# A change to a kernel

A Trainium2 kernel in Tile. Each change is traced through the code before it is run; then its result is given, and at the end why.

## The inputs

From the reference program:

~~~python
D_MODEL = 1024
BATCH = 1
SEQ = 2048
DEPTH = 1
GLA_HEADS = 4
GLA_DK = 64
GLA_DV = 128
GLA_QK_WIDTH = GLA_HEADS * GLA_DK
GLA_WIDTH = GLA_HEADS * GLA_DV
GATE_RANK = 16
GATE_NORMALIZER = 16.0
CHUNK = 64
CONV_WIDTH = D_MODEL // 2
CONV_GROUPS = 8
CONV_K = 3
MIX_WIDTH = GLA_WIDTH + CONV_WIDTH
D_FF = int(math.ceil(8 * D_MODEL / 3 / 256) * 256)
NORM_EPS = 1e-6
COL_Q = GLA_QK_WIDTH
COL_K = GLA_QK_WIDTH
COL_V = GLA_WIDTH
COL_G = GLA_WIDTH
COL_A = GATE_RANK
COL_CB = CONV_WIDTH
COL_CC = CONV_WIDTH
COL_CH = CONV_WIDTH
IN_COLS = COL_Q + COL_K + COL_V + COL_G + COL_A + COL_CB + COL_CC + COL_CH
kernel_name = "hymba_gla_shortconv_block"
_drawn_inputs = setup_inputs
def setup_inputs(seed: int = 0) -> dict:
    key = jax.random.key(seed)
    ks = jax.random.split(key, 16)
    f32 = jnp.float32
    n = lambda k, shape, scale: (jax.random.normal(k, shape, f32) * scale)
    return {
        "x": n(ks[0], (BATCH, SEQ, D_MODEL), 1.0),
        "norm1_g": 1.0 + n(ks[1], (DEPTH, D_MODEL), 0.02),
        "w_in": n(ks[2], (DEPTH, D_MODEL, IN_COLS), D_MODEL ** -0.5),
        "w_gate_up": n(ks[3], (DEPTH, GATE_RANK, GLA_QK_WIDTH), GATE_RANK ** -0.5),
        "b_gate": n(ks[4], (DEPTH, GLA_QK_WIDTH), 0.01),
        "gla_norm_g": 1.0 + n(ks[5], (DEPTH, GLA_DV), 0.02),
        "conv_w": n(ks[6], (DEPTH, CONV_K, CONV_WIDTH), CONV_K ** -0.5),
        "w_out": n(ks[7], (DEPTH, MIX_WIDTH, D_MODEL), MIX_WIDTH ** -0.5),
        "norm2_g": 1.0 + n(ks[8], (DEPTH, D_MODEL), 0.02),
        "w_ffn_gate": n(ks[9], (DEPTH, D_MODEL, D_FF), D_MODEL ** -0.5),
        "w_ffn_up": n(ks[10], (DEPTH, D_MODEL, D_FF), D_MODEL ** -0.5),
        "w_ffn_down": n(ks[11], (DEPTH, D_FF, D_MODEL), D_FF ** -0.5),
        "norm_f_g": 1.0 + n(ks[12], (D_MODEL,), 0.02),
    }
def setup_inputs(seed=0):
    import zlib
    import numpy as np
    out = dict(_drawn_inputs(seed))
    spreads = {}
    factors = {'b_gate': 8.0, 'gla_norm_g': 6.834, 'norm2_g': 4.98, 'norm_f_g': 2.887}
    for name, (base, spread) in spreads.items():
        noise = np.random.default_rng([zlib.crc32(name.encode()), seed]).standard_normal(out[name].shape)
        drawn = base * np.exp(spread * noise) if base else spread * noise
        out[name] = __import__('jax').numpy.asarray(drawn.astype(out[name].dtype))
    for name, factor in factors.items():
        out[name] = (out[name] * factor).astype(out[name].dtype)
    return out
~~~

## The kernel

This version passes the check below. Parts that the changes do not touch are left out, as marked.

~~~python
from contextlib import ExitStack
from collections import deque
from itertools import chain
import concourse.bass as bass
import concourse.tile as tile
from concourse import mybir
from concourse._compat import with_exitstack
from concourse.masks import make_identity
F32 = mybir.dt.float32
F32R = mybir.dt.float32r
U32 = mybir.dt.uint32
AF = mybir.ActivationFunctionType
ALU = mybir.AluOpType
PSUM = bass.MemoryType.PSUM
DRAM = bass.MemoryType.DRAM
P = 128
D = 1024
SEQ = 2048
PB = 512
NB = SEQ // PB
KD = D // P
PT = PB // P
HEADS = 4
DFF = 2816
NF = DFF // P
GROUPS = (0, 2, 5, 8)
LAST_GROUP = GROUPS[-1]
EARLY = 7
EPS = 1e-6
PRODUCTS = [
    ("A11", "B11"), ("S1", "T1"), ("S2", "T2"), ("A12", "B21"),
    ("S3", "T3"), ("S4", "B22"), ("A22", "T4"),
]
LATER = ("B21", "T3", "B22", "T4")
WHOLE = ("T3", "B22", "T4")
C_G1, C_G2, C_GF, C_BG, C_GN, C_CW = 0, 8, 16, 24, 26, 27
N_SMALL = 39
@with_exitstack
def tile_hymba_block(ctx, tc, x, xt, win, wa, wgu, wout, wffn, wdown, wdown_first, small, out):
    nc = tc.nc
    act, dve, pool, pe = nc.scalar, nc.vector, nc.gpsimd, nc.tensor
    def pool_of(name, bufs, **kw):
        return ctx.enter_context(tc.tile_pool(name=name, bufs=bufs, **kw))
    const = pool_of("const", 1)
    opp = pool_of("opp", 28)
    rawp = pool_of("rawp", 2)
    wqp = pool_of("wqp", 4)
    tp = pool_of("tp", 9)
    tiny = pool_of("tiny", 2)
    ps = pool_of("ps", 8, space=PSUM)
    dram = pool_of("dram", 1, space=DRAM)
    mixing = ExitStack()
    mixer = mixing.enter_context(tc.tile_pool(name="mixer", bufs=1))
    mtiny = mixing.enter_context(tc.tile_pool(name="mtiny", bufs=2))
    bx = [mixing.enter_context(tc.tile_pool(name="bx", bufs=11)), None]
    ident = mixer.tile([P, P], F32, name="ident")
    make_identity(nc, ident)
    ones = const.tile([P, P], F32, name="ones")
    dve.memset(ones[:], 1.0)
    mask = mixer.tile([P, 2, P], F32, name="mask")
    dve.memset(mask[:], 1.0)
    pool.affine_select(
        out=mask[:], in_=mask[:], compare_op=ALU.is_ge, fill=0.0, base=0,
        pattern=[[0, 2], [1, P]], channel_multiplier=-1,
    )
    one_t = ones[:, 0:1]
    eps = const.tile([P, 1], F32, name="eps")
    dve.memset(eps[:], EPS)
    sml = const.tile([P, N_SMALL], F32, name="sml")
    nc.sync.dma_start(sml[:], small)
    wgu_sb = mixer.tile([64, 256], F32, name="wgu_sb")
    wa_sb = mixer.tile([P, 23 * 32], F32R, name="wa_sb")
    dve.memset(wa_sb[:].bitcast(F32), 0.0)
    scores = mixer.tile([P, HEADS, P], F32, name="scores")
    dve.memset(scores[:], 0.0)
    carry = mixer.tile([P, HEADS, P], F32, name="carry")
    dve.memset(carry[:], 0.0)
    state = [mixer.tile([P, P], F32, name=f"state{i}") for i in range(2)]
    halo = mixer.tile([P, 4, 2], F32, name="halo")
    dve.memset(halo[:], 0.0)
    def scratch(name, n):
        return [
            [dram.tile([P, PB], F32, name=f"{name}{b}_{i}") for i in range(n)] for b in range(NB)
        ]
    s_kq, s_d, s_v, s_g = scratch("sk", 4), scratch("sd", 2), scratch("sv", 4), scratch("sg", 4)
    s_x1 = scratch("sx", KD)
    s_mix = [[dram.tile([P, 2, PB], F32, name=f"sm{b}_{k}") for k in range(4)] for b in range(NB)]
    s_gla = [dram.tile([P, HEADS, 2, PB], F32, name=f"sgla{b}") for b in range(NB)]
    s_act = [
        [
            {
                n: dram.tile([P, 2, PB], F32, name=f"sa{half}_{m}_{n}")
                for n in ("B11", "B12", "B21", "B22", "T1", "T2", "T3", "T4")
            }
            for m in range(NF // 2)
        ]
        for half in range(2)
    ]
    s_h2 = {n: [dram.tile([P, PB], F32, name=f"sf{n}_{k}") for k in range(4)] for n in LATER}
    def made_ahead(name, whole):
        return dram.tile([P, PB] if whole else [P, 2, PB], F32, name=name)
    s_h2p = {
        n: [made_ahead(f"sh{n}_{k}", True) for k in range(4)] for _, n in PRODUCTS
    }
    s_h1 = {
        n: [made_ahead(f"si{n}_{k}", n in WHOLE) for k in range(4)] for _, n in PRODUCTS
    }
    def col(c):
        return sml[:, c : c + 1]
    def bank(name="mm"):
        return ps.tile([P, PB], F32, name=name, tag="mm")
    def tt(name):
        return tp.tile([P, PB], F32, name=name, tag="t")
    def bt(name, shape=(P, PB)):
        return bx[0].tile(list(shape), F32, name=name, tag="b")
    def load(dst, src):
        return nc.sync.dma_start(dst, src)
    def store(dst, src):
        return nc.sync.dma_start(dst, src)
    last_hi, raw_loads = [], []
    strict, queue = [], {}
    def placed(engine, make):
        with ExitStack() as stack:
            if strict and engine in queue:
                stack.enter_context(tc.issue_after(queue[engine].ins))
            i = make()
        if strict:
            queue[engine] = i
        return i
    def split(src, hi, lo, rest="dve"):
        last_hi[:] = [placed("act", lambda: act.activation(hi, src, AF.Copy))]
        minus = (dve if rest == "dve" else pool).tensor_tensor
        return placed(rest, lambda: minus(lo, src, hi.bitcast(F32), ALU.subtract))
    def rsqrt(y, v, l, y0):
        placed("act", lambda: act.activation(l, v, AF.Ln))
        placed("act", lambda: act.activation(y0, l, AF.Exp, scale=-0.5))
        newton(y, v, l, y0)
    def newton(y, v, l, y0):
        placed("dve", lambda: dve.tensor_tensor(l, y0, y0, ALU.mult))
        placed("dve", lambda: dve.scalar_tensor_tensor(l, l, -0.5, v, ALU.mult, ALU.mult))
        placed("dve", lambda: dve.scalar_tensor_tensor(y, l, 1.5, y0, ALU.add, ALU.mult))
    def column_rstd(ssq, n, rb=None):
        rb = ssq if rb is None else rb
        tot = bank("tot")
        pe.matmul(tot[:], ones[:], ssq[:], start=True, stop=True)
        finish_rstd(rb, tot, n)
        return rb
    def both_rstd(ssq, rb):
        tot = [bank("tot") for _ in range(2)]
        for j in range(2):
            pe.matmul(tot[j][:], ones[:], ssq[j][:], start=True, stop=True)
        l, y0 = [[bt(n) for _ in range(2)] for n in ("l", "y0")]
        with tc.issue_after(last_silu[0].ins):
            last_exp[:] = [act.preload_act_table_set("natural_log_exp_and_others")]
# ... lines 155 to 167 left out
    def finish_rstd(v, tot, n, rb=None):
        l, y0 = bt("l"), bt("y0")
        act.activation(l[:], tot[:], AF.Ln, bias=eps[:], scale=1.0 / n)
        act.activation(y0[:], l[:], AF.Exp, scale=-0.5)
        dve.tensor_scalar(v[:], tot[:], 1.0 / n, EPS, ALU.mult, ALU.add)
        newton((v if rb is None else rb)[:], v[:], l[:], y0[:])
    background = []
    pace, ahead, hurry = [0], [], []
    def step():
        while background:
            try:
                next(background[0])
                return
            except StopIteration:
                background.pop(0)
    def tick():
        pace[0] += 1
        if pace[0] % 2 == 0 or hurry:
            step()
        elif ahead and pace[0] % 4 == 1:
            next(ahead[0], None)
    def begun(work, n):
        for _ in range(n):
            next(work)
            yield
    def together(*works):
        works = list(works)
        while works:
            works = [w for w in works if next(w, works) is None]
            yield
    def unhurried():
        hurry.clear()
        yield
    def pause(n):
        for _ in range(n):
            yield
    def drain_background(until=lambda: False):
        while background and not until():
            step()
    def split_op(src):
        o = opp.tile([P, 2, PB], F32R, name="op", tag="op")
        split(src, o[:, 0, :], o[:, 1, :])
        return o
    def no_operands():
        return {b: [] for _, b in PRODUCTS}
    def combine(src, g, rb, put):
        order = [kj for k in range(4) for kj in ((k, 0), (k, 1), (k + 4, 1), (k + 4, 0))]
        ahead = deque()
        def fetch():
            if order:
                k, j = order.pop(0)
                h = bt("h")
                load(h[:], src(k, j))
                ahead.append((k, j, h))
        def quad():
            k, j, h = ahead.popleft()
            fetch()
            with tc.issue_after(last_plus[0].ins):
                scaled(col(g + k), rb[j], h)
            return h
        fetch()
        fetch()
        for k in range(4):
            b11 = quad()
            put("B11", k, b11)
            yield
            b12, t1 = quad(), bt("t1")
            pool.tensor_tensor(t1[:], b12[:], b11[:], ALU.subtract)
            put("T1", k, t1)
            yield
            b22 = quad()
            pool.tensor_tensor(t1[:], b22[:], t1[:], ALU.subtract)
            put("T2", k, t1)
            yield
            pool.tensor_tensor(b12[:], b22[:], b12[:], ALU.subtract)
            put("T3", k, b12)
            yield
            b21 = quad()
            put("B21", k, b21)
            yield
            pool.tensor_tensor(t1[:], b21[:], t1[:], ALU.subtract)
            put("T4", k, t1)
            yield
            put("B22", k, b22)
            yield
    def build_first(h, raw):
# ... lines 254 to 257 left out
        def turn(n, i, rest="dve"):
            w[n] = weight_quarter(raw[:, i, :], rest)
        def fill(n):
            for _ in range(n):
                q = w["A11"][:, 0, :]
                placed("pe", lambda: pe.matmul(warm[:], q[:, 0:P], q, start=True, stop=True))
# ... lines 264 to 272 left out
        def scale():
            k, j = next(scale_next, (None, None))
            if j is not None:
                placed("dve", lambda: scaled(col(C_G1 + k), rbs[j], h[k, j]))
# ... lines 277 to 281 left out
        for k, j in places:
# ... lines 283 to 285 left out
            x = opp.tile([P, 2, PB], F32R, name="op", tag="op")
# ... lines 287 to 308 left out
        def difference(n, ks, beside=False):
            for k in ks:
                yy, aa, bb = [h[k + dk, j][:] for dk, j in terms[n]]
                if beside:
                    pool.tensor_tensor(yy, aa, bb, ALU.subtract)
                else:
                    placed("dve", lambda: dve.tensor_tensor(yy, aa, bb, ALU.subtract))
        def parts(n, ks):
            for k in ks:
                dk, j = terms[n][0]
                ops[n].append(split_op(h[k + dk, j][:]))
        return ops, [(r, j, o[r, j], True) for j in range(2) for r in range(2)], difference, parts
    def plain_unit(src, ops):
        with tc.issue_after(last_load[0].ins):
            raw = raw_weights(src)
        us, columns = [], (("B11", "B21"), ("B12", "B22"))
        rows_of = (0, 1), (3, 2)
        w = {0: [weight_quarter(raw[:, i, :]) for i in rows_of[0]]}
        for r in range(2):
            for j in range(2):
                o = bank()
                if (r, j) == (0, 1):
                    w[1] = [weight_quarter(raw[:, i, :]) for i in rows_of[1]]
                for i, n in enumerate(columns[j]):
                    for k in range(4):
                        product_step(o, w[r][i], ops[n], k, i == 0)
                    tick()
                us.append((r, j, settled(o, True), False))
        return us
    beside = []
    def weight_quarter(src, rest="dve"):
        n = src.shape[-1]
        if n > PB // 2:
            beside.clear()
            h = wqp.tile([P, 2, PB], F32R, name="wq", tag="wq")[:, :, 0:n]
        elif beside:
            h = beside.pop()
        else:
            both = wqp.tile([P, 2, PB], F32R, name="wq", tag="wq")
            beside.append(both[:, :, PB // 2 : PB // 2 + n])
            h = both[:, :, 0:n]
        split(src, h[:, 0, :], h[:, 1, :], rest)
        return h
    def raw_weights(src):
        n = src.shape[-1]
        raw = rawp.tile([P, 4 * PB], F32, name="raw", tag="raw")[:, 0 : 4 * n]
        raw = raw.rearrange("p (a n) -> p a n", a=4)
        raw_loads.append(load(raw, src))
        return raw
    def unit_weights(w, src, raw=None):
        raw = raw_weights(src) if raw is None else raw
        n = src.shape[-1]
        a11, a12, a22, a21 = [raw[:, i, :] for i in range(4)]
        s1 = rawp.tile([P, PB], F32, name="s1", tag="s1", bufs=1)[:, 0:n]
        w["A11"] = weight_quarter(a11)
        pool.tensor_tensor(s1, a21, a22, ALU.add)
        pool.tensor_tensor(a21, a11, a21, ALU.subtract)
        pool.tensor_tensor(a11, s1, a11, ALU.subtract)
        w["S1"] = weight_quarter(s1)
        yield
        w["S2"] = weight_quarter(a11)
        w["A12"] = weight_quarter(a12)
        w["S3"] = weight_quarter(a21)
        pool.tensor_tensor(a12, a12, a11, ALU.subtract)
        w["S4"] = weight_quarter(a12)
        w["A22"] = weight_quarter(a22)
    def product_step(o, w, op, k, first, s=slice(0, PB)):
        n = len(op)
        c = slice(k * P, (k + 1) * P)
        wh, wl = w[:, 0, c], w[:, 1, c]
        xh, xl = op[k][:, 0, s], op[k][:, 1, s]
        pe.matmul(o[:, s], wh, xh, start=first and k == 0, stop=False, skip_group_check=True)
        pe.matmul(o[:, s], wh, xl, start=False, stop=False, skip_group_check=True)
        return pe.matmul(o[:, s], wl, xh, start=False, stop=k == n - 1, skip_group_check=True)
    begun_weights, last_plus = [], []
    def begin_weights(src):
        w = {}
        making = unit_weights(w, src)
        next(making)
        begun_weights.append((w, making))
    def unit(src, ops, into=None, raw=None, onto=None):
# ... lines 390 to 396 left out
        def mul(i, o=None):
            first = o is None
            o = bank() if first else o
            n, m = PRODUCTS[i]
            split_whole(late.pop(i, ()))
            for k in range(len(ops[m])):
                product_step(o, w[n], ops[m], k, first)
            tick()
            return o
        def copied(name, o, at):
            if onto is not None:
                return plus(onto[at], o)
            t = tt(name) if into is None else into[at]
            act.activation(t[:], o[:], AF.Copy)
            return t
        def plus(t, o):
            last_plus[:] = [dve.tensor_tensor(t[:], o[:], t[:], ALU.add)]
            return t
# ... lines 415 to 426 left out
        if into or onto:
            copied("c21", oa, (1, 0))
        return [(0, 0, c11, False), (1, 1, c22, False), (0, 1, c12, False), (1, 0, oa, True)]
    def settled(c, in_psum):
        if not in_psum:
            return c
        s = tt("c11")
        act.activation(s[:], c[:], AF.Copy)
        return s
    last_silu, last_exp, late = [], [], {}
    def silu(c, in_psum):
        s = tt("sg") if in_psum else c
        with ExitStack() as stack:
            if last_exp:
                stack.enter_context(tc.issue_after(last_exp[0].ins))
            last_silu[:] = [act.activation(s[:], c[:], AF.Silu)]
        return s
    def row_stats(b):
        ssq = mtiny.tile([P, PT, 2], F32, name="ssq", tag="ssq")
        def fetch(t):
            xs = [bt("xn") for _ in range(2)]
            for e, xn in enumerate(xs):
                r0 = b * PB + t * P
                load(xn[:], x[r0 : r0 + P, e * PB : (e + 1) * PB])
            return xs
        nxt = fetch(0)
        yield
        for t in range(PT):
# ... lines 455 to 457 left out
            for e, xn in enumerate(xs):
                with tc.issue_after(queue["act"].ins):
                    act.activation(xn[:], xn[:], AF.Square, accum_out=ssq[:, t, e : e + 1])
            yield
        dve.tensor_tensor(ssq[:, :, 0], ssq[:, :, 0], ssq[:, :, 1], ALU.add)
        mean_square(ssq)
        rbs[b] = rows_rstd(ssq)
    def mean_square(ssq):
        v = ssq[:, :, 0]
        placed("dve", lambda: dve.tensor_scalar(v, v, 1.0 / D, EPS, ALU.mult, ALU.add))
    def rows_rstd(ssq):
        v = ssq[:, :, 0]
        l, y0 = [mtiny.tile([P, PT], F32, name=n, tag=n) for n in ("rl", "ry")]
        rsqrt(v, v, l[:], y0[:])
        rep = bt("rep", (P, PT, P))
        all4 = v.rearrange("p (t c) -> p t c", c=1).to_broadcast([P, PT, P])
        placed("dve", lambda: dve.tensor_copy(rep[:], all4))
        rb_ps = bank("rb_ps")
        for t in range(PT):
            to = rb_ps[:, t * P : (t + 1) * P]
            placed("pe", lambda: pe.transpose(to, rep[:, t, :], ident[:]))
        return rb_ps
    rbs, raws, last_load, rows, squares = {}, {}, [], {}, {}
    def row_squares(b, t):
        placed("act", lambda: act.activation(
            rows[b, t], rows[b, t], AF.Square, accum_out=squares[b][:, t, 0:1]
        ))
    def first_loads():
        raw = rawp.tile([P, 4, PB], F32, name="raw", tag="raw")
        def load_rows(b, ts):
            if b not in squares:
                squares[b] = mtiny.tile([P, PT, 2], F32, name="ssq", tag="ssq")
            for t in ts:
                xr = opp.tile([P, 2 * PB], F32, name="xr", tag="op")
                rows[b, t] = xr[:]
                r0 = b * PB + t * P
                load(xr[:], x[r0 : r0 + P, :])
        def load_columns(b, ks):
            for k in ks:
                h = raws[k, b] = tt("h") if len(raws) < 6 else bt("h")
                last_load[:] = [load(h[:], xt[b, :, k, :])]
        load_rows(0, range(PT))
        for i in (0, 3, 1, 2):
            raw_loads.append(load(raw[:, i, :], win[0][:, i, :]))
        load_columns(0, range(4))
        for ts, ks in (((0, 1), (4, 5)), ((2,), (6,)), ((3,), (7,))):
            load_rows(1, ts)
            load_columns(0, ks)
        load_columns(1, range(KD))
        return raw
    def scaled(g, rb, h):
        return dve.scalar_tensor_tensor(h[:], h[:], g, rb[:], ALU.mult, ALU.mult)
    def gate_weights():
        raw = bt("wa", (P, KD, 32))
        load(raw[:], wa)
        top = wa_sb[:, 0 : 12 * 32].rearrange("p (k e c) -> p k e c", e=6, c=16)
        low = wa_sb[:, 12 * 32 : 20 * 32].rearrange("p (k e c) -> p k e c", e=4, c=16)
        r0, r1 = raw[:, 0:4, 0:16], raw[:, 4:8, 0:16]
        split(r0, top[:, :, 2, :], top[:, :, 3, :])
        split(r0, top[:, :, 4, :], top[:, :, 5, :])
        split(r1, low[:, :, 2, :], low[:, :, 3, :])
        strict.clear()
        yield
    def opening(difference, parts):
        for ks in ((0, 1), (2, 3)):
            difference("T1", ks)
            parts("T1", ks)
            yield
        difference("T3", range(4), True)
        for ks in ((0, 1), (2, 3)):
            difference("T2", ks)
            parts("T2", ks)
            yield
        begin_weights(win[2])
        difference("T4", range(4), True)
        yield
        for ks in ((0, 1), (2, 3)):
            parts("T3", ks)
            yield
        yield
        for k in range(4):
            parts("T4", (k,))
            yield
    def h1_ahead():
        def put(n, k, h):
            if n in WHOLE:
                store(s_h1[n][k][:], h[:])
                return
            hi, lo = [bx[0].tile([P, PB], F32R, name=e, tag="b") for e in ("hi", "lo")]
            split(h[:], hi[:], lo[:])
            for e, y in enumerate((hi, lo)):
                store(s_h1[n][k][:, e, :], y[:].bitcast(F32))
        yield from combine(lambda k, j: xt[2 + j, :, k, :], C_G1, (rbs[2], rbs[3]), put)
    def load_pairs(src):
        ops = no_operands()
        for _, n in PRODUCTS:
            ops[n] = [(load_whole if n in WHOLE else load_pair)(p) for p in src[n]]
        return ops
    def load_whole(src):
        o = opp.tile([P, 2, PB], F32R, name="op", tag="op")
        load(o[:, 1, :].bitcast(F32), src[:])
        split(o[:, 1, :].bitcast(F32), o[:, 0, :], o[:, 1, :])
        return o
    def load_pair(src):
        o = opp.tile([P, 2, PB], F32R, name="op", tag="op")
        load(o[:].bitcast(F32), src[:])
        return o
    def gate(half, ops):
        a = bank("a_ps")
        names = "B11", "T1", "B21", "B22"
        for n in names:
            for k in range(4):
                q = {"B11": 3 * k + 1, "T1": 3 * k, "B21": 2 * k + 13, "B22": 2 * k + 12}[n]
                w = wa_sb[:, 32 * q : 32 * q + P]
                for e in range(2):
                    pe.matmul(
                        a[:], w, ops[n][k][:, e, :], start=(n, k, e) == ("B11", 0, 0),
                        stop=n == "B22" and k == 3 and e == 1, skip_group_check=True,
                    )
        a_sb = bt("a_sb")
        act.activation(a_sb[:], a[:], AF.Copy)
        yield
        for j in range(2):
            small = decays[2 * half + j] = [
                mtiny.tile([P, 2, PT], F32, name=n, tag=n, bufs=4) for n in ("em", "dn", "el")
            ]
            for i in range(2):
                z, r = bank("z"), slice(32 * j, 32 * j + 32)
                pe.matmul(
                    z[:], wgu_sb[r, i * P : (i + 1) * P], a_sb[r, :], start=True, stop=True
                )
                forget_gate(2 * half + j, i, z, *small)
                yield
    def forget_gate(b, i, z, em, dn, el):
        bg = col(C_BG + i)
        t1, t2 = bt("g1"), bt("g2")
        act.activation(t1[:], z[:], AF.Abs, bias=bg)
        dve.tensor_scalar(t2[:], z[:], bg, 0.0, ALU.add, ALU.min)
        act.activation(t1[:], t1[:], AF.Exp, scale=-1.0)
        act.activation(t1[:], t1[:], AF.Ln, bias=one_t)
        dve.tensor_tensor(t2[:], t2[:], t1[:], ALU.subtract)
        for t in range(PT):
            s = slice(t * P, (t + 1) * P)
            dve.tensor_tensor_scan(t1[:, s], ones[:], t2[:, s], 0.0, ALU.mult, ALU.add)
        bs = t1.rearrange("p (a b) -> p a b", b=P)
        dd = t2.rearrange("p (a b) -> p a b", b=P)
        act.activation(em[:, i, :], bs[:, :, 63], AF.Exp, scale=1.0 / 16.0)
        dve.tensor_tensor(dd, bs, bs[:, :, 63:64].to_broadcast([P, PT, P]), ALU.subtract)
        act.activation(el[:, i, :], dd[:, :, P - 1], AF.Exp, scale=1.0 / 16.0)
        dve.tensor_tensor(dn[:, i, :], em[:, i, :], el[:, i, :], ALU.mult)
        store(s_d[b][i][:], t2[:])
    def in_proj(half, ops, first=None, raws=()):
        def units():
            for u in range(12) if half else (0, 1, 2, 3, 6, 7, 8, 4, 5, 9, 10, 11):
                if half or u > 1:
                    us = unit(win[u], ops, raw=raws[u] if u < len(raws) else None)
                else:
                    us = plain_unit(win[u], ops) if u else first
                if half == 0 and u == 1:
                    del ops["B12"]
                yield us
# ... lines 619 to 624 left out
        for i0 in (0, 2):
            if not half and i0:
                hurry.append(True)
                output_gate(half, units)
                hurry.clear()
            cc = {(r, j): settled(c, p) for r, j, c, p in next(units)}
            ch = {(r, j): c for r, j, c, _ in next(units)}
            for r in range(2):
                i = i0 + r
                left = halo[:, i, :]
                for j in range(2):
                    s = tp.tile([P, PB + 2], F32, name="u", tag="t")
# ... lines 637 to 647 left out
            for r, j, c, _ in next(units):
                y = cc[r, j]
                dve.tensor_tensor(y[:], c[:], y[:], ALU.mult)
                hi = tp.tile([P, PB], F32R, name="hi", tag="t")
                split(y[:], hi[:], y[:].bitcast(F32R))
                dst = s_mix[2 * half + j][i0 + r]
                store(dst[:, 0, :], hi[:].bitcast(F32))
                store(dst[:, 1, :], y[:])
    def output_gate(half, units):
        for i0 in (0, 2):
            for r, j, c, p in next(units):
                store(s_g[2 * half + j][i0 + r][:], silu(c, p)[:])
        background.append(gla_half(half))
# ... lines 661 to 683 left out
    def gla_load(b, t):
        s = slice(t * P, (t + 1) * P)
        kq, e, vt, g = [bt(n, (P, 4, P)) for n in ("kq", "ee", "vt", "gt")]
        for dst, src in ((kq, s_kq[b]), (e[:, 2:4, :], s_d[b]), (vt, s_v[b]), (g, s_g[b])):
            for i, r in enumerate(src):
                load(dst[:, i, :], r[:, s])
        act.activation(e[:, 0:2, :], e[:, 2:4, :], AF.Exp, scale=-1.0 / 16.0)
        act.activation(e[:, 2:4, :], e[:, 2:4, :], AF.Exp, scale=1.0 / 16.0)
# ... lines 692 to 696 left out
    def gla_scores(b, t, kq, kt, v, g):
        sc = [ps.tile([P, 2, P], F32, name="sc", tag="mm") for _ in range(2)]
        for i in range(2):
            for e in range(2):
                r = slice(64 * e, 64 * e + 64)
                pe.matmul(sc[e][:, i, :], kq[r, i, :], kq[r, 2 + i, :], start=True, stop=True)
        smv = scores.rearrange("p (i e) c -> p e i c", e=2)
        for e in range(2):
            dve.copy_predicated(smv[:, e], mask[:].bitcast(U32), sc[e][:])
        kt_ps = ps.tile([P, 2, P], F32, name="kt_ps", tag="mm")
        for i in range(2):
            pe.transpose(kt_ps[:, i, :], kq[:, i, :], ident[:])
        v_ps = ps.tile([P, HEADS, P], F32, name="v_ps", tag="mm")
        for h in range(HEADS):
            pe.transpose(v_ps[:, h, :], v[:, h, :], ident[:])
        act.activation(kt[:, 0:2, :], kt_ps[:], AF.Copy)
        act.activation(v[:], v_ps[:], AF.Copy)
        if b or t:
            em = decays[b][0]
            for h in range(HEADS):
                i, r = h // 2, slice(64 * (h % 2), 64 * (h % 2) + 64)
                act.activation(carry[r, h, :], state[i][r, :], AF.Copy, scale=em[r, i, t : t + 1])
        return kq, kt, v, g
    def gla_outputs(b, t, kq, kt, v, g):
        first = b == 0 and t == 0
        _, dn, el = decays[b]
        o = ps.tile([P, HEADS, P], F32, name="o_ps", tag="mm")
        for h in range(HEADS):
            pe.matmul(o[:, h, :], scores[:, h, :], v[:, h, :], start=True, stop=first)
            if not first:
                pe.matmul(o[:, h, :], kq[:, 2 + h // 2, :], carry[:, h, :], start=False, stop=True)
        if b < NB - 1 or t < PT - 1:
            kv = ps.tile([P, 2, P], F32, name="kv", tag="mm")
            for i in range(2):
                for e in range(2):
                    pe.matmul(
                        kv[64 * e : 64 * e + 64, i, :], kt[:, i, 64 * e : 64 * e + 64],
                        v[:, 2 * i + e, :], start=True, stop=True,
                    )
            for i in range(2):
                last = el[:, i, t : t + 1]
                if first:
                    dve.tensor_scalar(state[i][:], kv[:, i, :], last, None, ALU.mult)
                else:
                    kvs = mtiny.tile([P, P], F32, name="kvs", tag="kvs", bufs=1)
                    dve.tensor_scalar(kvs[:], kv[:, i, :], last, None, ALU.mult)
                    dve.scalar_tensor_tensor(
                        state[i][:], state[i][:], dn[:, i, t : t + 1], kvs[:], ALU.mult, ALU.add
                    )
        ssq, l, y0 = [mtiny.tile([P, HEADS], F32, name=n, tag=n) for n in ("hsq", "hl", "hy")]
        sq = mtiny.tile([P, P], F32, name="sq", tag="rep")
        for h in range(HEADS):
            act.activation(sq[:], o[:, h, :], AF.Square, accum_out=ssq[:, h : h + 1])
        dve.tensor_scalar(ssq[:], ssq[:], 1.0 / P, EPS, ALU.mult, ALU.add)
        rsqrt(ssq[:], ssq[:], l[:], y0[:])
        osb = bt("osb", (P, HEADS, P))
        rs = ssq[:].rearrange("p (h c) -> p h c", c=1).to_broadcast([P, HEADS, P])
        dve.tensor_tensor(osb[:], o[:], rs, ALU.mult)
        return osb, g
    def gla_finish(b, t, osb, g):
        ot = ps.tile([P, HEADS, P], F32, name="ot", tag="mm")
        for h in range(HEADS):
            pe.transpose(ot[:, h, :], osb[:, h, :], ident[:])
        dve.scalar_tensor_tensor(osb[:], ot[:], col(C_GN), g[:], ALU.mult, ALU.mult)
        split(osb[:], g[:].bitcast(F32R), osb[:].bitcast(F32R))
        for e, y in enumerate((g, osb)):
            store(s_gla[b][:, :, e, t * P : (t + 1) * P], y[:])
    def plain_weights(src, n):
        raw = rawp.tile([P, 4, PB], F32, name="raw", tag="raw")
        load(raw[:, 0:n, :], src)
        for i in range(n):
            h = weight_quarter(raw[:, i, :])
            for k in range(4):
                yield h[:, 0, k * P : (k + 1) * P], h[:, 1, k * P : (k + 1) * P]
    def sum_squares(ssq, y, first):
        if first:
            act.activation(ssq[:], y, AF.Square)
        else:
            q = tt("q")
            act.activation(q[:], y, AF.Square)
            pool.tensor_tensor(ssq[:], ssq[:], q[:], ALU.add)
    def build_mix(half):
        def pair(b, k):
            return load_pair(s_gla[b][:, k] if k < HEADS else s_mix[b][k - HEADS])
        return [[pair(2 * half + j, k) for j in range(2)] for k in range(KD)]
    def out_proj(half, ops, ahead=None, rest=None):
        ssq = []
        ws = chain.from_iterable(plain_weights(wout[u], 4) for u in range(4))
        for d0 in range(0, KD, 2):
            o = {(e, j): bank() for e in range(2) for j in range(2)}
            for k in range(KD):
                for e in range(2):
                    wh, wl = next(ws)
                    for j in range(2):
                        m = ops[k][j]
                        pe.matmul(o[e, j][:], wh, m[:, 0, :], start=k == 0, stop=False)
                        pe.matmul(o[e, j][:], wh, m[:, 1, :], start=False, stop=False)
                    for j in range(2):
                        pe.matmul(
                            o[e, j][:], wl, ops[k][j][:, 0, :], start=False, stop=k == KD - 1
                        )
                if k == 3:
                    ys = {}
                    for e in range(2):
                        for j in range(2):
                            ys[e, j] = tt("y")
                            load(ys[e, j][:], xt[2 * half + j, :, d0 + e, :])
                if half:
                    for _ in range(1 if d0 == KD - 2 else 2):
                        next(rest if d0 == KD - 2 else ahead, None)
                tick()
            if d0 == 0:
                ssq += [
                    tiny.tile([P, PB], F32, name=f"ssx{j}", tag=f"ssx{j}", bufs=1)
# ... lines 811 to 820 left out
    def h2_first(ssq, ops):
# ... lines 822 to 824 left out
        for j in range(2):
            rb.append(tiny.tile([P, PB], F32, name="rb2", tag="rb"))
            column_rstd(ssq[j], D, rb[j])
            yield
        def put(n, k, h):
            if n in LATER:
                store(s_h2[n][k][:], h[:])
            else:
                ops[n].append(split_op(h[:]))
        yield from combine(lambda k, j: s_x1[j][k][:], C_G2, rb, put)
    def h2_rest(ops):
        hs = deque()
        order = [(n, k) for n in LATER for k in range(4)]
        def fetch():
            if order:
                n, k = order.pop(0)
                h = bt("h")
                load(h[:], s_h2[n][k][:])
                hs.append((n, h))
        for _ in range(4):
# ... lines 845 to 851 left out
    def h2_ahead(ssq):
        for _ in range(3):
            yield
        rb = [bank("rb_ps") for _ in range(2)]
        yield from both_rstd(ssq, rb)
        def put(n, k, h):
            store(s_h2p[n][k][:], h[:])
        yield from combine(lambda k, j: s_x1[2 + j][k][:], C_G2, rb, put)
    def load_h2():
        ops, loads = no_operands(), raw_loads[-1]
        for _, n in PRODUCTS:
            for k in range(4):
                o = opp.tile([P, 2, PB], F32R, name="op", tag="op")
                with tc.issue_after(loads.ins):
                    load(o[:, 1, :].bitcast(F32), s_h2p[n][k][:])
                ops[n].append(o)
        return ops
    def split_whole(ops):
        for o in ops:
            split(o[:, 1, :].bitcast(F32), o[:, 0, :], o[:, 1, :])
    def ffn_up(half, ops, raw=None):
        for m in range(NF // 2):
# ... lines 874 to 880 left out
            b11, b12, b21, b22 = [sg[r, j] for r in range(2) for j in range(2)]
            t1, t2, t3, t4 = [bt(n) for n in ("t1", "t2", "t3", "t4")]
            for y, p, q in ((t1, b12, b11), (t2, b22, t1), (t3, b22, b12), (t4, b21, t2)):
                pool.tensor_tensor(y[:], p[:], q[:], ALU.subtract)
            values = [("B11", b11), ("B21", b21), ("B22", b22)]
            if half == 1 and m >= LAST_GROUP:
                values.append(("B12", b12))
            values += [("T1", t1), ("T2", t2), ("T3", t3), ("T4", t4)]
            background.insert(0, split_later(s_act[half][m], values))
    def split_later(dst, values):
        for n, y in values:
            store_split(dst[n], y)
            yield
    def store_split(dst, y):
        o = bx[1].tile([P, 2, PB], F32R, name="so", tag="so")
        split(y[:], o[:, 0, :], o[:, 1, :])
        store(dst[:], o[:].bitcast(F32))
    def act_op(half, m, n):
        o = opp.tile([P, 2, PB], F32R, name="op", tag="op")
        load(o[:].bitcast(F32), s_act[half][m][n][:])
        return o
    def ffn_down(half):
        y, early = {}, {}
        raw = raw_weights(wdown_first[0])
        def group_op(m, n):
            return early.pop((m, n)) if (m, n) in early else act_op(half, m, n)
        for u, m0 in enumerate(GROUPS):
# ... lines 908 to 912 left out
            if last and half:
                begun = set()
                ssq = [
                    tiny.tile([P, PB], F32, name=f"ssx{j}", tag=f"ssx{j}", bufs=1) for j in range(2)
                ]
            for d0 in range(0, KD, 2):
# ... lines 919 to 923 left out
                if u == 0:
                    for d in (d0, d0 + 1):
                        if d < KD - 1:
                            pair = opp.tile([P, 2, PB], F32, name="y", tag="op")
                        for j in range(2):
                            y[d, j] = pair[:, j, :] if d < KD - 1 else bt("y")[:]
                    into = {(r, j): y[d0 + r, j] for r in range(2) for j in range(2)}
                    unit(src, ops, into, raw if d0 == 0 else None)
                    continue
                xs = []
                if u < 3:
                    for d in (d0, d0 + 1):
                        xs.append((y[d, u - 1], bt("x1")))
                        load(xs[-1][1][:], s_x1[2 * half + u - 1][d][:])
                if last and half and d0 == KD - 2:
                    last_unit(src, ops, [act_op(half, m, "B12") for m in ms], y, ssq)
# ... lines 940 to 952 left out
    def finish_later(half):
        ssq = [
            tiny.tile([P, PB], F32, name=f"ssx{j}", tag=f"ssx{j}", bufs=1) for j in range(2)
        ]
        for j in range(2):
            for d in range(KD):
                y = bt("y")
                load(y[:], s_x1[2 * half + j][d][:])
                yield
                sum_squares(ssq[j], y[:], d == 0)
        yield
        rb = [bank("rb_ps"), None]
        yield from both_rstd(ssq, rb)
        for j in range(2):
            if j:
                rb[1] = bank("rb_ps")
                act.activation(rb[1][:], ssq[1][:], AF.Copy)
            for d in range(KD):
                y = bt("y")
                load(y[:], s_x1[2 * half + j][d][:])
                yield
                dve.scalar_tensor_tensor(y[:], y[:], col(C_GF + d), rb[j][:], ALU.mult, ALU.mult)
                store(out[2 * half + j, :, d, :], y[:])
    def last_unit(src, ops, b12, y, ssq):
        raw = raw_weights(src)
        w = [weight_quarter(raw[:, i, :]) for i in (0, 1, 3, 2)]
        columns = (ops["B11"], ops["B21"]), (b12, ops["B22"])
        with tc.issue_after(last_hi[0].ins):
            act.preload_act_table_set("natural_log_exp_and_others")
        known = bt("known", (P, P + KD))
        means, gains = known[:, 0:P], known[:, P : P + KD]
        dve.memset(means, 1.0 / D)
        dve.tensor_scalar(gains, sml[:, C_GF : C_GF + KD], -0.5, None, ALU.mult)
        halves = slice(0, PB // 2), slice(PB // 2, PB)
        whole = slice(0, PB)
        queues = {}
        def queued(eng, issue):
            with ExitStack() as stack:
                if eng in queues:
                    stack.enter_context(tc.issue_after(queues[eng].ins))
                queues[eng] = issue()
        def steps(o, r, j, s):
            for i in range(2):
                for k in range(len(b12)):
                    queued(pe, lambda: product_step(o, w[2 * r + i], columns[j][i], k, i == 0, s))
                    yield
        def product(r, j, s):
            o = bank()
            for _ in steps(o, r, j, s):
                pass
            return o
        def residual(o, r, j, s):
            yy = y[KD - 2 + r, j][:, s]
            queued(dve, lambda: dve.tensor_tensor(yy, o[:, s], yy, ALU.add))
            q = tt("q")
            act.activation(q[:, s], yy, AF.Square)
            return q
        def summed(tot, q, s, first=False, last=False):
            queued(pe, lambda: pe.matmul(tot[:, s], means, q[:, s], start=first, stop=last))
        def logs(j, tot, s):
            l, y0 = bt("l"), bt("y0")
            act.activation(l[:, s], tot[:, s], AF.Ln, bias=eps[:])
            act.activation(y0[:, s], l[:, s], AF.Exp, scale=-0.5)
            return l, y0
        def factor(j, tot, s, l, y0):
            rb = bank("rb")
            queued(dve, lambda: dve.tensor_tensor(l[:, s], y0[:, s], y0[:, s], ALU.mult))
            queued(
# ... lines 1021 to 1032 left out
        def scale(ds, j, s, rb):
            for d in ds:
                yy, g = y[d, j][:, s], gains[:, d : d + 1]
                queued(
                    dve,
                    lambda: dve.scalar_tensor_tensor(yy, yy, g, rb[:, s], ALU.mult, ALU.mult),
                )
                store(out[2 + j, :, d, s], yy)
        def scale_beside(ds, j, s):
            for d in ds:
                yy = y[d, j][:, s]
                pool.tensor_tensor(yy, yy, ssq[j][:, s], ALU.mult)
                store(out[2 + j, :, d, s], yy)
# ... lines 1046 to 1050 left out
        sa, sb = halves
        tot = [bank("tot") for _ in range(3)]
        o = product(0, 0, whole)
        q = residual(o, 0, 0, whole)
# ... lines 1055 to 1060 left out
        pool.tensor_tensor(ssq[1][:, sa], ssq[1][:, sa], p[:, sa], ALU.add)
        summed(tot[0], ssq[0], whole, first=True)
        o = bank()
        for n, _ in enumerate(steps(o, 1, 1, sa)):
            if n == 2:
                summed(tot[0], q7, whole, last=True)
        l0 = logs(0, tot[0], whole)
        p7 = residual(o, 1, 1, sa)
        o = product(0, 1, sb)
        summed(tot[1], ssq[1], sa, first=True)
        rb0 = factor(0, tot[0], whole, *l0)
        act.activation(ssq[0][:], rb0[:], AF.Copy)
        scale_beside(range(KD - 1), 0, whole)
        scale((KD - 1,), 0, whole, rb0)
        r = residual(o, 0, 1, sb)
        o = bank()
        for n, _ in enumerate(steps(o, 1, 1, sb)):
            if n == 0:
                summed(tot[1], p7, sa, last=True)
        l1 = logs(1, tot[1], sa)
        summed(tot[2], ssq[1], sb, first=True)
        summed(tot[2], r, sb)
        rb1 = factor(1, tot[1], sa, *l1)
        r7 = residual(o, 1, 1, sb)
        scale((0, 1), 1, sa, rb1)
        summed(tot[2], r7, sb, last=True)
        l2 = logs(1, tot[2], sb)
        scale((2, 3, 4, 5, 6, 7), 1, sa, rb1)
        rb2 = factor(1, tot[2], sb, *l2)
        act.activation(ssq[1][:, sb], rb2[:, sb], AF.Copy)
        scale_beside((0, 1), 1, sb)
        scale((2, 3, 4, 5, 6, 7), 1, sb, rb2)
    act.preload_act_table_set("natural_log_exp_and_others")
    strict.append(True)
    raw = first_loads()
    for i in range(4):
        load(wgu_sb[16 * i : 16 * i + 16, :], wgu[0:16, :])
    ops, first, difference, parts = build_first(raws, raw)
    hurry.append(True)
    background.extend(
        [
            opening(difference, parts), gate_weights(), gate(0, ops),
            together(row_stats(2), row_stats(3)), unhurried(), h1_ahead(),
        ]
    )
    in_proj(0, ops, first)
    drain_background(lambda: len(background) < 2)
    raws = [raw_weights(win[u]) for u in range(2)]
    ops = load_pairs(s_h1)
    first_gla = background.pop(0)
    background.extend([begun(first_gla, 10), gate(1, ops), first_gla])
    in_proj(1, ops, raws=raws)
    drain_background(lambda: (1, PT - 1) in done)
    ssq = out_proj(0, build_mix(0))
    drain_background(lambda: (3, PT - 1) in done)
    h2 = no_operands()
    ssq = out_proj(1, build_mix(1), h2_first(ssq, h2), h2_rest(h2))
    ahead.append(h2_ahead(ssq))
    mixing.close()
    bx[:] = [
        ctx.enter_context(tc.tile_pool(name=n, bufs=bufs, reuse_waits="tile"))
        for n, bufs in (("fx", 11), ("fo", 3))
    ]
    ffn_up(0, h2)
    ffn_down(0)
    raw = raw_weights(wffn[0])
    ffn_up(1, load_h2(), raw)
# ... lines 1128 to 1131 left out
_INS = ["x", "xt", "win", "wa", "wgu", "wout", "wffn", "wdown", "wdown_first", "small"]
_OUTS = [((NB, P, KD, PB), "float32")]
def _layout(i):
# ... lines 1135 to 1140 left out
    def tiles(m, c0):
        return m[:, c0 : c0 + P].reshape(-1, P, P)
    def unit(m, c0, c1):
        t0, t1 = tiles(m, c0), tiles(m, c1)
        quads = [t0[:4], t0[4:], t1[4:], t1[:4]]
        return np.stack(quads).transpose(2, 0, 1, 3).reshape(P, 4, PB)
# ... lines 1147 to 1150 left out
    wa[:, :, :16] = w[:, a : a + 16].reshape(KD, P, 16).transpose(1, 0, 2)
    wgu = np.zeros((4, 32, 256), w.dtype)
    wgu[:, :16] = np.asarray(i["w_gate_up"])[0]
    wg, wu = np.asarray(i["w_ffn_gate"])[0], np.asarray(i["w_ffn_up"])[0]
    ff = []
    for m in range(NF // 2):
        ff += [unit(s, 2 * m * P, (2 * m + 1) * P) for s in (wg, wu)]
    def stream(m, n, group):
        t = np.stack([tiles(m, d * P) for d in range(KD)])
        t = t.reshape(KD // group, group, -1, P, P).transpose(0, 2, 1, 3, 4).reshape(n, 16, P, P)
        return t.transpose(0, 2, 1, 3).reshape(n, P, 4, PB)
    wd = np.asarray(i["w_ffn_down"])[0]
    def down(m0, n):
        us = []
        for d0 in range(0, KD, 2):
            t0, t1 = [tiles(wd, (d0 + e) * P)[2 * m0 : 2 * (m0 + n)] for e in range(2)]
            us.append(np.stack([t0[0::2], t0[1::2], t1[1::2], t1[0::2]]))
        return np.stack(us).transpose(0, 3, 1, 2, 4).reshape(-1, P, 4, n * P)
# ... lines 1169 to 1178 left out
    return {
# ... lines 1180 to 1182 left out
        "wa": wa,
        "wgu": wgu.reshape(P, 256),
        "wout": c(stream(np.asarray(i["w_out"])[0], 4, 2)),
        "wffn": c(np.stack(ff)),
# ... lines 1187 to 1190 left out
def kernel(**inputs):
# ... lines 1192 to 1199 left out
    for name in _INS:
        a = given[name]
        arrays[f"in_{name}_dram"] = a
        args.append(
            nc.dram_tensor(
# ... lines 1205 to 1207 left out
    for i, (shape, dtype) in enumerate(_OUTS):
        dt = _mybir.dt.from_np(_np.dtype(dtype))
        args.append(nc.dram_tensor(f"out_{i}_dram", shape, dt, kind="ExternalOutput").ap())
    with _tile.TileContext(nc, schedule_with_timeline_sim=True) as tc:
        tile_hymba_block(tc, *args)
    r = _run(nc, [arrays], core_ids=[0])
# ... lines 1214 to 1216 left out
~~~

## The check

Each version is built for the chip and then run in the instruction-level simulator with its race detector on. The run must end, and the outputs must be finite and agree with the reference within bounds. A version can fail by a data race, a semaphore race, a deadlock, NaN or inf, wrong values, a read of memory that it has not written, or a refusal by the build. The simulator fills memory that was never written with NaN and refuses most reads of bytes that still belong to an earlier tile. Tile gives a tile its slot at its first write; tiles of one tag take their slots in the order in which the code first writes them, while other ready work may be reordered; a deadlock over slots is found when the kernel is built.

## Change 1, to the kernel above

~~~diff
--- before.py
+++ after.py
@@ -68,7 +68,7 @@
     dve.memset(eps[:], EPS)
     sml = const.tile([P, N_SMALL], F32, name="sml")
     nc.sync.dma_start(sml[:], small)
-    wgu_sb = mixer.tile([64, 256], F32, name="wgu_sb")
+    wz = mixer.tile([P, 2, 256], F32R, name="wz")
     wa_sb = mixer.tile([P, 23 * 32], F32R, name="wa_sb")
     dve.memset(wa_sb[:].bitcast(F32), 0.0)
     scores = mixer.tile([P, HEADS, P], F32, name="scores")
@@ -510,12 +510,16 @@
     def gate_weights():
         raw = bt("wa", (P, KD, 32))
         load(raw[:], wa)
-        top = wa_sb[:, 0 : 12 * 32].rearrange("p (k e c) -> p k e c", e=6, c=16)
-        low = wa_sb[:, 12 * 32 : 20 * 32].rearrange("p (k e c) -> p k e c", e=4, c=16)
-        r0, r1 = raw[:, 0:4, 0:16], raw[:, 4:8, 0:16]
-        split(r0, top[:, :, 2, :], top[:, :, 3, :])
-        split(r0, top[:, :, 4, :], top[:, :, 5, :])
-        split(r1, low[:, :, 2, :], low[:, :, 3, :])
+        top = wa_sb[:, 0 : 12 * 32].rearrange("p (m f b e c) -> p m f b e c", m=2, f=3, b=2, e=2)
+        low = wa_sb[:, 12 * 32 : 20 * 32].rearrange("p (m f b e c) -> p m f b e c", m=2, f=2, b=2, e=2)
+        r0, r1 = [
+            raw[:, s, 0:16].rearrange("p (m b) c -> p m b c", m=2) for s in (slice(0, 4), slice(4, 8))
+        ]
+        for m in range(2):
+            for f in (1, 2):
+                split(r0[:, m], top[:, m, f, :, 0, :], top[:, m, f, :, 1, :])
+            split(r1[:, m], low[:, m, 1, :, 0, :], low[:, m, 1, :, 1, :])
+        split(wgu_sb[:], wz[:, 0, :], wz[:, 1, :])
         strict.clear()
         yield
     def opening(difference, parts):
@@ -567,25 +571,30 @@
         names = "B11", "T1", "B21", "B22"
         for n in names:
             for k in range(4):
-                q = {"B11": 3 * k + 1, "T1": 3 * k, "B21": 2 * k + 13, "B22": 2 * k + 12}[n]
+                m, b = divmod(k, 2)
+                q = b + {"B11": 6 * m + 2, "T1": 6 * m, "B21": 4 * m + 14, "B22": 4 * m + 12}[n]
                 w = wa_sb[:, 32 * q : 32 * q + P]
                 for e in range(2):
                     pe.matmul(
                         a[:], w, ops[n][k][:, e, :], start=(n, k, e) == ("B11", 0, 0),
                         stop=n == "B22" and k == 3 and e == 1, skip_group_check=True,
                     )
-        a_sb = bt("a_sb")
+        a_sb = bx[0].tile([P, PB], F32R, name="a_sb", tag="b")
         act.activation(a_sb[:], a[:], AF.Copy)
+        for j in range(2):
+            hi, lo = [slice(64 * j + 32 * e, 64 * j + 32 * e + 32) for e in range(2)]
+            dve.tensor_tensor(a_sb[lo, :], a[hi, :], a_sb[hi, :].bitcast(F32), ALU.subtract)
         yield
         for j in range(2):
             small = decays[2 * half + j] = [
                 mtiny.tile([P, 2, PT], F32, name=n, tag=n, bufs=4) for n in ("em", "dn", "el")
             ]
             for i in range(2):
-                z, r = bank("z"), slice(32 * j, 32 * j + 32)
-                pe.matmul(
-                    z[:], wgu_sb[r, i * P : (i + 1) * P], a_sb[r, :], start=True, stop=True
-                )
+                z = bank("z")
+                for e in range(2):
+                    r = slice(64 * j, 64 * j + 64 - 32 * e)
+                    w = wz[r, e, i * P : (i + 1) * P]
+                    pe.matmul(z[:], w, a_sb[r, :], start=e == 0, stop=e == 1)
                 forget_gate(2 * half + j, i, z, *small)
                 yield
     def forget_gate(b, i, z, em, dn, el):
@@ -744,12 +753,11 @@
                         state[i][:], state[i][:], dn[:, i, t : t + 1], kvs[:], ALU.mult, ALU.add
                     )
         ssq, l, y0 = [mtiny.tile([P, HEADS], F32, name=n, tag=n) for n in ("hsq", "hl", "hy")]
-        sq = mtiny.tile([P, P], F32, name="sq", tag="rep")
+        osb = bt("osb", (P, HEADS, P))
         for h in range(HEADS):
-            act.activation(sq[:], o[:, h, :], AF.Square, accum_out=ssq[:, h : h + 1])
+            act.activation(osb[:, h, :], o[:, h, :], AF.Square, accum_out=ssq[:, h : h + 1])
         dve.tensor_scalar(ssq[:], ssq[:], 1.0 / P, EPS, ALU.mult, ALU.add)
         rsqrt(ssq[:], ssq[:], l[:], y0[:])
-        osb = bt("osb", (P, HEADS, P))
         rs = ssq[:].rearrange("p (h c) -> p h c", c=1).to_broadcast([P, HEADS, P])
         dve.tensor_tensor(osb[:], o[:], rs, ALU.mult)
         return osb, g
@@ -1093,7 +1101,8 @@
     act.preload_act_table_set("natural_log_exp_and_others")
     strict.append(True)
     raw = first_loads()
-    for i in range(4):
+    wgu_sb = bt("wgu_sb", (P, 256))
+    for i in range(8):
         load(wgu_sb[16 * i : 16 * i + 16, :], wgu[0:16, :])
     ops, first, difference, parts = build_first(raws, raw)
     hurry.append(True)
~~~

### Trace

1. The hunks, in order.
   - Constants: `wgu_sb` leaves `mixer` ([64, 256] F32, 1024 B per partition). `wz` enters `mixer` ([P, 2, 256] F32R, 2048 B).
   - `gate_weights`: new views of `wa_sb`, six splits into it instead of three, plus `split(wgu_sb[:], wz[:, 0, :], wz[:, 1, :])`.
   - `gate`: new block index `q`. `a_sb` becomes F32R under tag "b", two DVE subtractions are added, and each `z` takes two F32R matmuls.
   - `gla_outputs`: `sq` (mtiny, tag "rep", 2 × 512 B) goes. Squares are written into `osb`, which is now made earlier (tag "b").
   - Main body: `wgu_sb = bt("wgu_sb", (P, 256))` takes a slot of tag "b" in pool "bx", and eight loads fill it instead of four.

2. Space. `mixer` grows by 1024 B and `mtiny` loses the two "rep" slots of 512 B. No other printed line of `mtiny` uses tag "rep", because `rep` in `rows_rstd` is a `bt` tile. The sums balance, and tag "b" keeps its 11 slots of 2048 B.

3. Layout of `wa_sb`. Does each 32-column block hold what `gate` expects?
   - In `top`, 384 = 2·3·2·2·16, so block 6m+2f+b holds (m, f, b). f=0 stays zero from the memset, and f=1 and f=2 hold k=2m+b.
   - In `low`, 256 = 2·2·2·2·16, so block 12+4m+2f+b is data for f=1 only.
   - `r0[:, m]` is [P, 2, 16] and matches `top[:, m, f, :, 0, :]`.

4. Trips of `gate`; a matmul spans blocks q to q+3, giving output rows 0, 32, 64 and 96 on.
   - B11, k=0: q=2, so row group 0 is block 2 (k=0) and group 2 is block 4 (k=0, f=2).
   - B11, k=3: q=9, with blocks 9 and 11, both k=3.
   - T1, k=1: q=1, so group 0 is block 1 (zero) and group 2 is block 3 (k=1).
   - B21, k=3: q=19, with block 19 data and block 21 zero. The last column is 32·19+128 = 736 = 23·32, in bounds.
   - B22, k=2: q=16, zero, then block 18, data.
   - Rows 0:32 are thus half j=0 and rows 64:96 are j=1. Groups 1 and 3 take finite leftovers, which step 5 shows overwritten.

5. The new split of `a`. The copy rounds all 128 rows into `a_sb`. Then `dve.tensor_tensor(a_sb[lo, :], a[hi, :], a_sb[hi, :].bitcast(F32), ALU.subtract)` writes rows 32:64 from rows 0:32, and rows 96:128 from rows 64:96. One input is in PSUM and one in SBUF, so the one-PSUM-input limit that the Trainium skill gives for VectorE holds, and both inputs start in the same quadrant. The output starts in another quadrant over 32 partitions; in the skill's account of held Vector instructions the output's quadrant is judged apart from the inputs', so this shape is an ordinary case. Both rows 32:64 and 96:128 are overwritten before the `z` matmuls read them, an order Tile keeps by data dependency.

6. Arithmetic of `z`. For j=1, e=0, `r` is 64:128: `wz` high times the high and low rows of `a_sb`. For e=1, `r` is 64:96: `wz` low times the high rows. The weight rows repeat every 16, and eight loads of 16 fill all 128 rows of `wgu_sb`. The sum is hi·hi + hi·lo + lo·hi, as in `product_step`. Both operands are F32R, and `start`/`stop` bracket one bank. The rows of the second matmul lie inside those of the first. The values close.

7. `osb` as a home for squares. Each head writes `osb[:, h, :]`, and then `dve.tensor_tensor(osb[:], o[:], rs, ALU.mult)` overwrites all of it. Only `accum_out` is used from the squares. Between the new and the old first write of `osb` no other "b" tile is first written, so the tag's order is unchanged.

8. Slots of tag "b" at the opening. Who holds the 11 slots when the next "b" tile is first written? In `first_loads`, `h = raws[k, b] = tt("h") if len(raws) < 6 else bt("h")`.
   - `load_columns(0, range(4))` gives lengths 0 to 3, all `tt`.
   - (4, 5) gives lengths 4 and 5, `tt`.
   - (6,) and (7,) give two `bt`.
   - `load_columns(1, range(KD))` gives eight `bt`.

   That is 10 of 11. Before the change one slot was left over. Now `wgu_sb` is first written right after, by its loads, and is the eleventh. The tag is full.

9. What asks for the twelfth? `rows_rstd` has `rep = bt("rep", (P, PT, P))`, and from `rep` come the transposes into `rb_ps`. In `build_first`, `placed("dve", lambda: scaled(col(C_G1 + k), rbs[j], h[k, j]))` needs `rbs[0]` and `rbs[1]`. The only printed maker of such a bank is `rows_rstd`. Its call for blocks 0 and 1 would lie in the partly omitted `build_first`, but its `placed` wrappers and the printed `squares`/`row_squares` fit that use. `rep` for block 0 is therefore first written after the loads of `wgu_sb`, and must wait for one of the eleven to be released.

10. Can any of the eleven be released first?
    - The ten `h` tiles: each is scaled in place with `rbs[j]`, and later read by splits and by `difference`. `scaled` needs the bank, the bank needs `rep`, and `rep` needs the slot. None is released first.
    - `wgu_sb`: its only readers are the two instructions of `split(wgu_sb[:], ...)` in `gate_weights`. The generator stands second in `background`, behind `opening(difference, parts)`. Its split is issued while `strict` still holds, since `strict.clear()` comes after it.

11. Could the scheduler hoist the split of `wgu_sb`, since its data need only the loads? `placed("act", ...)` enters `tc.issue_after(queue["act"].ins)`, chaining each ACT instruction behind the previous one in code order. Ahead of it in that chain stand the splits of `opening`: `parts("T1", ks)` calls `split_op(h[k + dk, j][:])`, whose source is a difference of scaled `h`, and so of `rbs`. The split of `wa` stands ahead as well, and `raw = bt("wa", ...)` is itself a later "b" tile whose first write comes after `rep`. The hoist is excluded by both edges.

12. The cycle: `rep`'s write waits for a "b" slot; the `wgu_sb` slot waits for its split; that split waits behind ACT splits of scaled columns; those wait for `rbs`; `rbs` waits for `rep`. Nothing in it depends on timing.

13. Weighing. Steps 2 to 7 leave the new layout, the arithmetic and the operands sound, so wrong values and a refusal over operands rank low. The slot cycle of steps 8 to 12 is met in the opening, on every schedule, and a cycle over slots is found when the kernel is built. The one unseen link is that `build_first` gets its banks through `rows_rstd`. The forecast is a deadlock at build over tag "b".

Verdict before the run: it deadlocks (chance of passing: 7 in 100).

### Result

The version deadlocked.

~~~text
DeadlockException: Deadlock detected!
Tile rep_552 (needed by I-553, InstTensorCopy from kernel.py::474) is waiting for a slot of tag 'b' of pool 'bx' (bufs=11); all of that tag's slots are held by h_502, h_506, h_508, h_510, h_512, h_514, h_516, h_518, h_520, h_522, wgu_sb_524.
Tile raw_884 (needed by I-885, InstDMACopy from kernel.py::117) is waiting for a slot of tag 'raw' (without tag= or offset=, a tile's tag is its name) of pool 'rawp' (bufs=2); all of that tag's slots are held by raw_469, raw_767.
If the tiles on a line above must be live at the same time, raise bufs= for their tag or give some of them another tag.
  line 1220, in kernel: with _tile.TileContext(nc, schedule_with_timeline_sim=True) as tc:
~~~

## Trying a fix

Steps 8 to 12 found it: ten `h` tiles (h_502 to h_522) and wgu_sb_524 hold the 11 slots rep_552 needs. raw_884, behind raw_469 and raw_767, is likely downstream. The gate-up weights need space outside the opening's slots; half of the `wa` tile's slot is free.

~~~diff
--- before.py
+++ after.py
@@ -509,6 +509,9 @@
         return dve.scalar_tensor_tensor(h[:], h[:], g, rb[:], ALU.mult, ALU.mult)
     def gate_weights():
-        raw = bt("wa", (P, KD, 32))
-        load(raw[:], wa)
+        raw = bt("wa", (P, 2 * KD, 32))
+        load(raw[:, 0:KD, :], wa)
+        wgu_sb = raw[:, KD : 2 * KD, :].rearrange("p a b -> p (a b)")
+        for i in range(8):
+            load(wgu_sb[16 * i : 16 * i + 16, :], wgu[0:16, :])
         top = wa_sb[:, 0 : 12 * 32].rearrange("p (m f b e c) -> p m f b e c", m=2, f=3, b=2, e=2)
         low = wa_sb[:, 12 * 32 : 20 * 32].rearrange("p (m f b e c) -> p m f b e c", m=2, f=2, b=2, e=2)
@@ -1102,7 +1105,4 @@
     strict.append(True)
     raw = first_loads()
-    wgu_sb = bt("wgu_sb", (P, 256))
-    for i in range(8):
-        load(wgu_sb[16 * i : 16 * i + 16, :], wgu[0:16, :])
     ops, first, difference, parts = build_first(raws, raw)
     hurry.append(True)
~~~

The opening again leaves one "b" slot for `rep`. The shared tile holds 16·32 floats, 2048 B, exactly one slot, so `gate_weights` requests one tile as before the change. Its two halves are disjoint, and all nine loads precede the splits that release it. The new risks are the later place of the eight loads and a fault the deadlock hid, in the `z` matmuls or the earlier first write of `osb`; steps 3 to 7 make these small. Chance of passing: 85 in 100.

The patched version passed the check.

The run confirms that the opening no longer stalls and that the values stay within bounds; the patched version was not run on a chip. The patch cures the fault: no slot of tag "b" is held for `wgu_sb` when `rep` is first written. It gives up the early start of the eight loads, and the `wa` slot now stays held until the split of `wgu_sb`. The run does not prove that `raw_884` was downstream, only that it stalls no longer.

## Why change 1 failed

A tile takes its slot at its first write, as the stated check says, and keeps it until its last access, which is how Tile releases a tile. When the tiles written ahead of `rep` fill the tag, at least one of them must therefore be released by work that does not need `rep`; here none is. Before the change `wgu_sb` was a `mixer` tile with its own space, so it took none of the opening's slots.

On a chip. The build stops while the instructions are being ordered, so no program exists and nothing reaches a chip.

The trace in hindsight. Step 8 decided it by counting the holders at the first write of `wgu_sb`; steps 10 and 11 hold too, and turn a full tag into a cycle.

Step 9 rested on the left-out part of `build_first` for the call that makes `rbs[0]` and `rbs[1]`; the message settles that `rep` is the tile waiting. Step 11's exclusion of a hoist, through `placed` and `issue_after`, agrees with `wgu_sb` still being held. The pass of the patched version, which keeps the changed layout, `z` products and `osb` squares, supports steps 3 to 7 in the simulator. The trace did not foresee the second waiting line, for tag "raw".

To carry over. When a change moves a long-lived tile into a shared tag, count the slots already held at its first write. If it fills the tag, check that at least one holder can reach its last access without work that needs the tag's next tile.
